# Two hybrid attention layers, an mLSTM-Hyena mixer and expert-choice MoE

A Trainium2 kernel in Tile, and a series of changes to it. Each change is traced through the code, then its result is given.

The kernel keeps 256 rows of width 1,024 in the SBUF tile x and runs two mixed layers, an mLSTM-Hyena mixer, a routed 16-expert feed-forward stage and a final norm on it. The mixer and layer projections split fp32 operands into high and low parts and multiply them on TensorE into PSUM; ScalarE and VectorE do most of the elementwise work and sync-queue DMAs stream the weights. Arena hands out tagged 2 KiB tiles, and in the expert stage the free arena tags, old weight and activation buffers and two extra pools become a ring of weight slots. Each expert multiplies 32 gathered rows by gate and up weights, then by down weights, and a matmul with the scaled one-hot matrix gives the rows that VectorE adds into x. Tile generates every semaphore, and a tile gets its slot at its first write, once the earlier holder has had its last access.

## The inputs

The reference program's inputs, by name, type and shape:

~~~text
x: float32 [1, 256, 1024]
norm1_g: float32 [2, 1024]
w_in: float32 [2, 1024, 7680]
attn_q_norm_g: float32 [2, 64]
attn_k_norm_g: float32 [2, 64]
attn_sinks: float32 [2, 8]
w_attn_o: float32 [2, 512, 1024]
rwkv_shift_mu: float32 [2, 1792]
rwkv_w0: float32 [2, 512]
rwkv_w2: float32 [2, 64, 512]
rwkv_a0: float32 [2, 512]
rwkv_a2: float32 [2, 64, 512]
rwkv_g2: float32 [2, 128, 512]
rwkv_k_k: float32 [2, 512]
rwkv_k_a: float32 [2, 512]
rwkv_r_k: float32 [2, 8, 64]
rwkv_lnx_g: float32 [2, 512]
rwkv_lnx_b: float32 [2, 512]
w_rwkv_o: float32 [2, 512, 1024]
w_ret_o: float32 [2, 512, 1024]
w_out: float32 [2, 1024, 1024]
norm2_g: float32 [2, 1024]
w_ffn_gate: float32 [2, 1024, 2816]
w_ffn_up: float32 [2, 1024, 2816]
w_ffn_down: float32 [2, 2816, 1024]
c_2: float32 [1, 1024]
w_ada_2: float32 [1, 1024, 6144]
b_ada_2: float32 [1, 6144]
g_mix_2: float32 [1, 1024]
w_in_2: float32 [1, 1024, 3600]
b_in_2: float32 [1, 3600]
conv_qk_w_2: float32 [1, 3, 1024]
conv_qk_b_2: float32 [1, 1024]
mlstm_norm_g_2: float32 [1, 512]
conv_hy_w_2: float32 [1, 3, 1536]
conv_hy_b_2: float32 [1, 1536]
hy_w1_2: float32 [1, 33, 64]
hy_b1_2: float32 [1, 64]
hy_w2_2: float32 [1, 64, 64]
hy_b2_2: float32 [1, 64]
hy_w3_2: float32 [1, 64, 2048]
hy_freq_2: float32 [1, 64]
hy_deltas_2: float32 [1, 2048]
hy_bias_2: float32 [1, 2, 512]
hyena_norm_g_2: float32 [1, 512]
w_out_2: float32 [1, 1024, 1024]
g_ffn_2: float32 [1, 1024]
w_router_2: float32 [1, 1024, 16]
w_gate_2: float32 [1, 16, 1024, 2048]
w_up_2: float32 [1, 16, 1024, 2048]
w_down_2: float32 [1, 16, 2048, 1024]
g_final_2: float32 [1024]
~~~

## The kernel

This version passes the check below. Parts that the changes do not touch are left out, as marked.

~~~python
import math
from contextlib import ExitStack
import concourse.bass as bass
import concourse.tile as tile
from concourse import mybir
from concourse._compat import with_exitstack
F32 = mybir.dt.float32
F32R = mybir.dt.float32r
I32 = mybir.dt.int32
AF = mybir.ActivationFunctionType
ALU = mybir.AluOpType
PSUM = bass.MemoryType.PSUM
MUL, ADD, SUB, MAX, MIN = ALU.mult, ALU.add, ALU.subtract, ALU.max, ALU.min
P = 128
T = 256
D = 1024
DEPTH = 2
DFF = 2816
EXP_NEG_HALF = math.exp(-0.5)
NEG_BIG = -1.0e30
class Cols:
    def __init__(self):
        self.off, self.n = {}, 0
    def add(self, name, width):
        self.off[name] = (self.n, width)
        self.n += width
    def __getitem__(self, name):
        return self.off[name]
def const_cols():
    c = Cols()
    for name, w in (("ident", 128), ("ones", 128), ("gmask", 4)):
        c.add(name, w)
    return c
def const1_cols():
    c = Cols()
    for name, w in (
        ("bones", 128), ("hsel", 64), ("hselT", 256), ("mra", 128), ("lvl", 320), ("m1", 64),
        ("i64", 64), ("scanm", 256), ("cos", 256), ("sin", 256), ("perm", 128), ("band", 256),
    ):
        c.add(name, w)
    return c
def layer_cols():
    c = Cols()
    for name, w in (
        ("n1", 8), ("n2", 8), ("mu", 14), ("w0", 4), ("a0", 4), ("kk", 4), ("ka", 4), ("rk", 4),
        ("lg", 4), ("lb", 4), ("qg", 1), ("kg", 1), ("sink", 8),
    ):
        c.add(name, w)
    return c
def block2_cols():
    c = Cols()
    for name, w in (
        ("gmix", 8), ("gffn", 8), ("c", 8), ("negt", 2), ("hy", 3), ("bg", 1), ("bhx", 12), ("chw", 36), ("chb", 12),
        ("bqk", 8), ("cqw", 24), ("cqb", 8), ("mng", 4), ("hng", 4), ("bo", 4), ("bada", 48),
    ):
        c.add(name, w)
    return c
def const2_cols():
    c = Cols()
    for name, w in (("triu", 128), ("tril", 128), ("mtriu", 128), ("mtril", 128), ("gsel", 128), ("gselT", 512), ("iota", 32)):
        c.add(name, w)
    return c
CC = const_cols()
C1 = const1_cols()
LC = layer_cols()
BC = block2_cols()
C2 = const2_cols()
class Arena:
    late = False
    def join(self, o):
        self.free += o.free
        self.of.update(o.of)
    def __init__(self, pool, n, pre="a"):
        self.pool, self.free, self.of, self.cnt, self.pre = pool, [f"{pre}{i}" for i in range(n)], {}, 0, pre
        self.low = n
    def get(self, shape=(P, 2, 256), dt=F32):
        tag = self.free.pop(-min(6, len(self.free)) if self.late else 0)
        self.low = min(self.low, len(self.free))
        self.cnt += 1
        t = self.pool.tile(list(shape), dt, tag=tag, name=f"{self.pre}t{self.cnt}")
        self.of[id(t)] = (t, tag)
        return t
    def put(self, *ts):
        for t in ts:
            _, tag = self.of.pop(id(t))
            self.free.append(tag)
class Core:
    def __init__(self, ctx, tc):
        self.ctx, self.tc, self.nc = ctx, tc, tc.nc
        self.n = 0
    def pool(self, name, bufs, ctx=None, **kw):
        return (ctx or self.ctx).enter_context(self.tc.tile_pool(name=name, bufs=bufs, reuse_waits="tile", **kw))
    def nm(self, s):
        self.n += 1
        return f"{s}{self.n}"
    def ps(self, shape, tag="mx", n="ps"):
        return getattr(self, tag).tile([P] + list(shape), F32, tag=tag, name=self.nm(n))
    def st(self, shape, tag, bufs=1, dt=F32):
        return self.sm.tile([P] + list(shape), dt, tag=tag, name=self.nm(tag), bufs=bufs)
    def k2(self, shape=(2, 256), dt=F32):
        return self.st(shape, "k2", 2, dt)
    def mm(self, out, lhsT, rhs, start, stop, **kw):
        self.nc.tensor.matmul(out, lhsT, rhs, start=start, stop=stop, skip_group_check=True, **kw)
    def tr(self, out, in_):
        n = in_.shape[0]
        self.nc.tensor.transpose(out, in_, self.ident[0:n, 0:n])
    def act(self, out, in_, f, **kw):
        self.nc.scalar.activation(out, in_, f, **kw)
    def cp(self, out, in_):
        self.nc.scalar.copy(out, in_)
    def vcp(self, out, in_):
        self.nc.vector.tensor_copy(out, in_)
    def tt(self, out, a, b, op):
        self.nc.vector.tensor_tensor(out, a, b, op)
    def ts(self, out, a, s1, s2, op0, op1=None):
        if op1 is None:
            self.nc.vector.tensor_scalar(out, a, s1, None, op0=op0)
        else:
            self.nc.vector.tensor_scalar(out, a, s1, s2, op0=op0, op1=op1)
    def stt(self, out, a, s, b, op0, op1):
        self.nc.vector.scalar_tensor_tensor(out, a, s, b, op0=op0, op1=op1)
    def split(self, hi, lo, src):
        self.cp(hi, src)
        self.tt(lo, src, hi.bitcast(F32), SUB)
    def rsqrt_cols(self, out, x, t, h):
        v = self.nc.vector
        n = x.shape[-1]
        v.tensor_scalar(t.bitcast(I32), x.bitcast(I32), 1, None, op0=ALU.logical_shift_right)
        v.tensor_scalar(out.bitcast(I32), t.bitcast(I32), -1.0, float(0x5F3759DF), op0=MUL, op1=ADD)
        self.ts(h, x, -0.5, None, MUL)
        for _ in range(3):
            for i in range(n):
                c = slice(i, i + 1)
                self.stt(t[:, c], out[:, c], out[:, c], h[:, c], MUL, MUL)
            self.stt(out, t, 1.5, out, ADD, MUL)
    def rsqrt(self, out, x, t):
        v = self.nc.vector
        v.tensor_scalar(t.bitcast(I32), x.bitcast(I32), 1, None, op0=ALU.logical_shift_right)
        v.tensor_scalar(out.bitcast(I32), t.bitcast(I32), -1.0, float(0x5F3759DF), op0=MUL, op1=ADD)
        for _ in range(3):
            self.tt(t, out, out, MUL)
            self.stt(t, t, -0.5, x, MUL, MUL)
            self.stt(out, t, 1.5, out, ADD, MUL)
    def group_rstd(self, sqs, sel, scale, eps, clamp=None, tag="mx"):
        ps = self.ps([64], tag, "ss")
        for n, (b, s) in enumerate(sqs):
            for g in range(4):
                self.mm(ps[32 * g:32 * g + 32, :], sel[:, b * 32:b * 32 + 32], s[:, 64 * g:64 * g + 64],
                        n == 0, n == len(sqs) - 1)
        x, t, r = (self.st([64], tag + n, 2) for n in ("gx", "gt", "gr"))
        if clamp is None:
            self.ts(x[:], ps[:], scale, eps, MUL, ADD)
        else:
            self.ts(x[:], ps[:], clamp, None, MAX)
        self.rsqrt(r[:], x[:], t[:])
# ... lines 156 to 159 left out
    def group_bc(self, out, ex, selT, b):
        self.mm(out, selT[:, b * 128:b * 128 + 128], ex[:].rearrange("p a b -> p (a b)"), True, True)
    def wload(self, src, a):
        raw = self.rawp.tile([P, 1024], F32, tag="raw", name=self.nm("raw"))
        n = 1
        for s in src.shape[1:]:
            n *= s
        self.nc.sync.dma_start(raw[:, :n].rearrange("p (a b) -> p a b", a=a), src)
        return self.wsplit(raw, n)
    def wsplit(self, raw, n=1024):
        hi = self.whp.tile([P, 1024], F32R, tag="whi", name=self.nm("whi"))
        lo = self.whp.tile([P, 1024], F32R, tag="wlo", name=self.nm("wlo"))
        self.split(hi[:, :n], lo[:, :n], raw[:, :n])
        return hi, lo
    def cols(self, w, c0, ncol=256):
        return lambda h: self.wload(w[:, 4 * h:4 * h + 4, c0:c0 + ncol], 4)
    def proj_cm(self, load, H, ncol=256):
        nb = ncol // 128
# ... lines 178 to 182 left out
                for k4 in range(4):
                    k = h * 4 + k4
                    sl = slice(k4 * ncol + b * 128, k4 * ncol + b * 128 + 128)
                    for i, (wi, hj) in enumerate(((0, 0), (0, 1), (1, 0))):
                        self.mm(ps[:, b, :], w[wi][:, sl], H[hj][:, k, :], first, h == 1 and k4 == 3 and i == 2)
                        first = False
        return ps
    def proj_tm(self, load, H):
        ps = self.ps([2, 256], "pj", "pj")
        for h in range(2):
            self.tm_half(load(h), H, h, ps)
        return ps
    def tm_half(self, w, H, h, ps):
        for i in range(2):
            for k4 in range(4):
                k = h * 4 + k4
                for n, (wi, hj) in enumerate(((0, 0), (0, 1), (1, 0))):
                    self.mm(ps[:, i, :], H[hj][:, k, i * 128:i * 128 + 128], w[wi][:, k4 * 256:k4 * 256 + 256],
                            h == 0 and i == 0 and k4 == 0 and n == 0, h == 1 and k4 == 3 and n == 2)
    def ring(self, src, a):
        col = []
        slot = self.rg.pop(0)
        self.rg.append(slot)
        for pool, tag, w in slot:
            c, m = 512 * len(col), 2048 // a
            t = pool.tile([P, w], F32, tag=tag, name=self.nm("ring"))
            if w >= m:
                self.nc.sync.dma_start(t[:].rearrange("p (a b) -> p a b", b=m), src[:, c // m:(c + w) // m, :])
            else:
                self.nc.sync.dma_start(t[:], src[:, c // m, c % m:c % m + w])
            col += [t[:, o:o + 512] for o in range(0, w, 512)]
        return col
    def arena_ring(self, tags):
        f = [(self.A.pool, t, 512) for t in tags]
        self.rg += [f[n:n + 4] for n in range(0, len(f) - 3, 4)]
    def row_rstd(self, x, junk):
        ss, t, r, h2 = self.st([4], "ss", 2), self.st([2], "sst", 2), self.st([2], "ssr", 2), self.st([2], "ssh", 2)
        s2 = self.st([2], "ss2", 2)
        for i in range(2):
            for h in range(2):
                self.act(junk(i, h), x[:, i, h * 512:h * 512 + 512], AF.Square, accum_out=ss[:, 2 * i + h:2 * i + h + 1])
        sv = ss[:].rearrange("p (i h) -> p i h", i=2)
        self.tt(s2[:].unsqueeze(2), sv[:, :, 0:1], sv[:, :, 1:2], ADD)
        self.ts(s2[:], s2[:], 1.0 / D, 1e-6, MUL, ADD)
        self.rsqrt_cols(r[:], s2[:], t[:], h2[:])
        return r
    def norm_rows(self, x):
        xn = [[self.A.get((P, 512)) for _ in range(2)] for _ in range(2)]
        r = self.row_rstd(x, lambda i, h: xn[i][h][:])
        for h in range(2):
            for i in range(2):
                self.ts(xn[i][h][:], x[:, i, h * 512:h * 512 + 512], r[:, i:i + 1], None, MUL)
        return xn
    def norm_T(self, x, gain, bias=None, tag="mx"):
        xn = self.norm_rows(x)
        hi = self.hp.tile([P, 8, T], F32R, tag="hTh", name=self.nm("hTh"))
        lo = self.hp.tile([P, 8, T], F32R, tag="hTl", name=self.nm("hTl"))
        for k2 in range(4):
# ... lines 241 to 245 left out
            for kk in range(2):
                k = k2 * 2 + kk
                if bias is None:
                    self.act(hi[:, k, :], ps[:, kk, :], AF.Copy, scale=gain[:, k:k + 1])
                    self.stt(lo[:, k, :], ps[:, kk, :], gain[:, k:k + 1], hi[:, k, :].bitcast(F32), MUL, SUB)
                else:
                    tmp = self.st([256], "hb", 2)
                    self.ts(tmp[:], ps[:, kk, :], gain[:, k:k + 1], bias[:, k:k + 1], MUL, ADD)
# ... lines 254 to 256 left out
def fl(t):
    return t[:].rearrange("p a b -> p (a b)")
BC3 = lambda ap, n: ap.unsqueeze(1).to_broadcast([P, n, ap.shape[-1]])
def rwkv_unit(K, pv, wl, u, z, zw, lw, sg, tap):
    A, nc = K.R, K.nc
    zr, zk, zv = z
    lp = lambda n: K.lp(pv, n)[:, 2 * u:2 * u + 2]
    c8 = lambda t: t[:].rearrange("p b (c t) -> p (b c) t", c=4)
    cq = lambda t: t[:].rearrange("p b (m q t) -> p (b m) q t", m=2, q=2)
    hw = K.st([4], "hw", 2)
    K.ts(hw[:, 0:2], lp("w0"), 0.5, None, MUL)
# ... lines 268 to 274 left out
    for c in range(2):
        K.act(ld[:, c, :], ps[:, c, :], AF.Tanh, scale=0.5, bias=hw[:, c:c + 1])
        K.act(tha[:, c, :], pa[:, c, :], AF.Tanh, scale=0.5, bias=hw[:, 2 + c:3 + c])
    K.ts(ld[:], ld[:], 1.0, -0.5 * EXP_NEG_HALF, ADD, MUL)
    cum = A.get()
    for c in range(2):
        nc.vector.tensor_tensor_scan(cum[:, c, :], K.c1("scanm"), ld[:, c, :], 0.0, op0=MUL, op1=ADD)
    A.put(ld)
    G = K.st([8, 65], "gpad", 2)
    nc.vector.memset(G[:, :, 0:1], 1.0)
    K.act(G[:, :, 1:65], c8(cum), AF.Exp)
    gi = A.get()
    K.act(gi[:], cum[:], AF.Exp, scale=-1.0)
    A.put(cum)
    kn, sq = A.get(), A.get()
    for c in range(2):
        K.act(sq[:, c, :], zk[:, c, :], AF.Square, scale=lp("kk")[:, c:c + 1])
    ex = K.group_rstd([(c, sq[:, c, :]) for c in range(2)], K.c1("hsel"), 1.0, 0.0, clamp=1e-24, tag="rx")
    A.put(sq)
# ... lines 294 to 305 left out
    KB, RA = K.st([4, 2, 128], "KB"), K.st([8, 128], "RA", 2)
    half = lambda s: slice(64 * s, 64 * s + 64)
    bh = A.get()
    K.stt(bh[:], tha[:], 1.0, kn[:], ADD, MUL)
# ... lines 310 to 320 left out
    SC = [[A.get((P, 4, 128)) for _ in range(2)] for _ in range(2)]
    X, Y = K.st([8, 64], "iX", 2), K.st([8, 64], "iY")
    flat = lambda t: t[:].rearrange("p a b -> p (a b)")
    for q in range(2):
        for p in range(2):
# ... lines 326 to 332 left out
    VW = [A.get((P, 2, 4, 64)) for _ in range(2)]
# ... lines 334 to 340 left out
    KT = [A.get((P, 3, 128)) for _ in range(2)]
# ... lines 342 to 346 left out
    K.tt(X[:], X[:], BC3(K.c1("i64"), 8), ADD)
    nc.vector.transpose(flat(Y), flat(X))
    tiles = [(4 * p + bm, half(1 - q), SC[p][q][half(1 - q), bm, 64:128])
             for p in range(2) for bm in range(4) for q in range(2)]
    for lv in range(5):
# ... lines 352 to 360 left out
        if lv < 4:
            Y = K.st([8, 64], "iY")
            nc.vector.transpose(flat(Y), flat(X))
    mv = A.get((P, 2, 4, 64))
    ps = K.ps([2, 4, 64], "rx", n="mv")
# ... lines 366 to 369 left out
    K.cp(mv[:], ps[:])
    yp = K.ps([2, 256], "ac", "yp")
    S = None
    for c in range(4):
        m, q = c // 2, c % 2
        br = half(1 - q)
        if S is None:
            U = mv[br, m]
        else:
            Ut = K.st([4, 64], "uu", 2)
            U = Ut[br]
# ... lines 381 to 395 left out
        if c < 3:
# ... lines 397 to 401 left out
            if S is None:
                for b in range(2):
                    K.ts(Sn[:, b, :], ps[:, b, :], gc[b], None, MUL)
            else:
                for b in range(2):
                    K.act(S[:, b, :], S[:, b, :], AF.Copy, scale=gc[b])
                    K.stt(Sn[:, b, :], ps[:, b, :], gc[b], S[:, b, :], MUL, ADD)
            S = Sn
# ... lines 410 to 442 left out
def rotate(K, t):
    ps = K.ps([2, 256], n="sw")
    for c in range(2):
        K.mm(ps[:, c, :], K.c1("perm"), t[:, c, :], True, True)
    K.tt(t[:], t[:], BC3(K.c1("cos"), 2), MUL)
    tm = K.k2()
    K.tt(tm[:], ps[:], BC3(K.c1("sin"), 2), MUL)
    K.tt(t[:], t[:], tm[:], ADD)
# ... lines 451 to 550 left out
def layer(K, l, x, W, tap, mid, low, side):
    A, nc = K.A, K.nc
    pv = K.pvp.tile([P, LC.n], F32, tag="pv", name=K.nm("pv"))
    nc.sync.dma_start(pv[:], W["lpar"][l])
    wl = K.pvp.tile([P, 1024], F32, tag="wl", name=K.nm("wl"))
# ... lines 556 to 559 left out
    H = K.norm_T(x, K.lp(pv, "n1"))
# ... lines 561 to 564 left out
    def shifted(c0, blk):
        dst = K.R.get()
        ps = K.proj_cm(cols(c0), H)
        for c in range(2):
            d, g = dst[:, c, :], blk + c
            K.act(d, ps[:, c, :], AF.Copy, scale=m1[:, g:g + 1])
            K.stt(d[:, 1:256], ps[:, c, 0:255], mu[:, g:g + 1], d[:, 1:256], MUL, ADD)
        return dst
# ... lines 573 to 585 left out
    def plain(c0):
        d = A.get()
        K.cp(d[:], K.proj_cm(cols(c0), H)[:])
        return d
    def silu2(c0):
        g = A.get()
        ps = K.proj_cm(cols(c0), H)
        K.act(g[:], ps[:], AF.Tanh, scale=0.5)
        K.stt(g[:], g[:], 1.0, ps[:], ADD, MUL)
        return g
# ... lines 596 to 602 left out
    def qload(u):
        def load(h):
            raw = K.rawp.tile([P, 1024], F32, tag="raw", name=K.nm("raw"))
            rv = raw[:].rearrange("p (k h c d) -> p k h c d", k=4, h=2, c=2)
            for c in range(2):
                for hh in range(2):
                    nc.sync.dma_start(rv[:, :, hh, c, :], wq[:, 4 * h:4 * h + 4, c, 2 * u + hh, :])
            return K.wsplit(raw)
        return load
# ... lines 612 to 620 left out
    for br, wn in ((2, "w_ret_o"), (0, "w_attn_o"), (1, "w_rwkv_o")):
# ... lines 622 to 632 left out
        for s in range(4):
            wsrc = W[wn][l][:, s * 256:s * 256 + 256]
            if br == 0:
                raw = K.rawp.tile([P, 1024], F32, tag="raw", name=K.nm("raw"))
# ... lines 637 to 660 left out
    M = (K.hp.tile([P, 8, T], F32R, tag="hTh", name=K.nm("mTh")),
         K.hp.tile([P, 8, T], F32R, tag="hTl", name=K.nm("mTl")))
# ... lines 663 to 679 left out
    NF = DFF // 256
    def down(f, h):
        for c in range(2):
            w = K.wload(wd[:, 2 * f + c:2 * f + c + 1, :], 1)
            for i in range(2):
                for n in range(2):
                    for q, (wi, hj) in enumerate(((0, 0), (0, 1), (1, 0))):
                        K.mm(acc[2 * i + n][:], h[hj][:, c, i * 128:i * 128 + 128],
                             w[wi][:, n * 512:n * 512 + 512], f == 0 and c == 0 and q == 0,
                             f == NF - 1 and c == 1 and q == 2)
# ... lines 690 to 711 left out
def ada_steps(K, W, mc):
    nc = K.nc
    wa = W["w_ada"].rearrange("(k p) n -> p k n", p=P)
    for n in range(12):
        acc = K.adp.tile([P, 512], F32, tag="aac", name=K.nm("aac"), bufs=2)
        for k in range(8):
            raw = K.adp.tile([P, 512], F32, tag="ara", name=K.nm("ara"), bufs=3)
# ... lines 719 to 731 left out
def row_bc(K, mc, m, out, tag):
    for h in range(2):
        ps = K.ps([512], tag, "mr")
        for q in range(4):
            k = 8 * m + 4 * h + q
            K.mm(ps[:, q * 128:q * 128 + 128], mc[:, k:k + 1].to_broadcast([P, P]), K.ident, True, True)
        K.cp(out[h], ps[:])
# ... lines 739 to 751 left out
def hyena_spectra(K, W, out):
# ... lines 753 to 769 left out
    F = [K.R.get((P, 4, 128)) for _ in range(2)]
# ... lines 771 to 774 left out
    for o in range(2):
# ... lines 776 to 794 left out
        def product(lhs, rhs):
            ps = K.ps([512], tag="rx", n="sp")
            for tt in range(2):
                K.mm(ps[:], lhs(tt), rhs[tt][:], tt == 0, tt == 1)
            return ps
        yield
        Q = []
# ... lines 802 to 807 left out
        R = []
# ... lines 809 to 816 left out
def conv3(K, ps, dst, bias, w, cb):
    u = K.st([258], "cu", 3)
    K.nc.gpsimd.memset(u[:, 0:1], 0.0)
    K.nc.gpsimd.memset(u[:, 257:258], 0.0)
    K.act(u[:, 1:257], ps, AF.Identity, bias=bias)
    K.act(dst, u[:, 1:257], AF.Identity, bias=cb, scale=w(1))
    K.stt(dst, u[:, 0:256], w(0), dst, MUL, ADD)
    K.stt(dst, u[:, 2:258], w(2), dst, MUL, ADD)
def mlstm(K, q, k, vx, sgo, gT, tap):
# ... lines 826 to 856 left out
    M = K.st([3, 384], "mrow")
# ... lines 858 to 879 left out
    for h in range(4):
        E = K.ps([2, 256], "ac", "E")
        K.mm(E[:], K.c("ident")[0:4, h:h + 1].to_broadcast([4, P]), nM[0:4].rearrange("p d t -> p (d t)"), True, True)
        S = K.ps([2, 256], "ac", "S")
# ... lines 884 to 943 left out
def hyena_conv(K, u, spec, F):
    A = K.A
# ... lines 946 to 961 left out
def mixer2(K, x, W, mc, gt1, spectra, steps, route, tap):
# ... lines 963 to 966 left out
    H = K.norm_T(x, sv, mc[:, 0:8])
    for _ in steps:
        pass
    F = spectra[2]
# ... lines 971 to 976 left out
    for g in range(2):
        for s in range(2):
            ps = K.proj_cm(cols(g * 512 + s * 256), H)
            t = A.get()
            for c in range(2):
                blk = g * 4 + 2 * s + c
                conv3(K, ps[:, c, :], t[:, c, :], p2("bqk")[:, blk:blk + 1],
                      lambda j: p2("cqw")[:, j * 8 + blk:j * 8 + blk + 1], p2("cqb")[:, blk:blk + 1])
            th = A.get()
            K.act(th[:], t[:], AF.Tanh, scale=0.5)
            K.stt(t[:], th[:], 1.0, t[:], ADD, MUL)
            A.put(th)
            qk.append(t)
    vx = K.st([2, 4, 130], "vx")
    nc.vector.memset(vx[:, :, :, 128:130], 1.0)
    bv = K.st([512], "bv")
    nc.sync.dma_start(bv[:], W["bv"].to_broadcast([P, 512]))
# ... lines 994 to 1001 left out
    for s in range(2):
        t = A.get()
        ps = K.proj_cm(cols(1536 + s * 256), H)
        for c in range(2):
            b = 2 * s + c
            K.act(t[:, c, :], ps[:, c, :], AF.Tanh, scale=0.5, bias=hb[:, b:b + 1])
        K.ts(t[:], t[:], 0.5, 0.5, MUL, ADD)
        sgo.append(t)
# ... lines 1010 to 1012 left out
    for g, nm in ((2, "z"), (0, "x1"), (1, "x2")):
        hyo[nm] = []
        for s in range(2):
            t = A.get()
            ps = K.proj_cm(cols(2064 + g * 512 + s * 256), H)
            for c in range(2):
                blk = g * 4 + 2 * s + c
                conv3(K, ps[:, c, :], t[:, c, :], p2("bhx")[:, blk:blk + 1],
                      lambda j: p2("chw")[:, j * 12 + blk:j * 12 + blk + 1], p2("chb")[:, blk:blk + 1])
            hyo[nm].append(t)
    tok = {}
# ... lines 1024 to 1031 left out
    CI = [A.get(), A.get()]
    for i in range(2):
        nc.sync.dma_start(fl(CI[i]), W["dfti"][:, i * 512:i * 512 + 512])
    Y = hyena_conv(K, tok["z"], spectra[0], F)
# ... lines 1036 to 1042 left out
    A.put(*tok["x1"], *Y)
    A.late = True
    Y = hyena_conv(K, z1, spectra[1], F)
    A.put(*z1, *spectra[1], *F)
    ym = []
    sqs = []
    for b2 in range(2):
# ... lines 1050 to 1055 left out
        K.tt(z2[:], ps[:], hyo["x2"][b2][:], MUL)
        K.act(sq[:], z2[:], AF.Square)
        ym.append(z2)
        sqs.append(sq)
# ... lines 1060 to 1069 left out
    M = (K.hp.tile([P, 8, T], F32R, tag="hTh", name=K.nm("mTh")),
         K.hp.tile([P, 8, T], F32R, tag="hTl", name=K.nm("mTl")))
# ... lines 1072 to 1074 left out
    wo = W["w_out2"].rearrange("(k p) n -> p k n", p=P)
    pso = [K.ps([2, 256], t, "wo") for t in ("pj", "pj", "ac", "ac")]
    for h in range(2):
        for s in range(4):
            K.tm_half(K.cols(wo, s * 256)(h), M, h, pso[s])
    for s in range(4):
        tm = A.get()
        K.tt(tm[:], pso[s][:], BC3(gt1[s // 2][:, (s % 2) * 256:(s % 2) * 256 + 256], 2), MUL)
        xs = x[:, :, s * 256:s * 256 + 256]
        K.tt(xs, xs, tm[:], ADD)
        A.put(tm)
        route.add(s)
    tap("x2_mid", fl(x))
class Router:
    def __init__(self, K, x, W, mc):
        self.K, self.x = K, x
        self.sv = K.pp.tile([P, 8], F32, tag="sv2", name="sv2")
# ... lines 1092 to 1100 left out
        K.cp(self.lb[:], ps[:])
        self.ss = K.st([2, 4], "rss")
        self.lg, self.xp = None, []
    def split(self, s):
        hi, lo = self.K.A.get(dt=F32R), self.K.A.get(dt=F32R)
        self.K.split(hi[:], lo[:], self.x[:, :, s * 256:s * 256 + 256])
        self.xp.append((hi, lo))
    def add(self, s):
        K = self.K
        if s:
            self.split(s - 1)
        if self.lg is None:
            self.lg = K.ps([2, 16], "rx", "lg")
        xT, junk = K.A.get(), K.A.get()
        ps = K.ps([2, 256], n="tp")
        for kk in range(2):
# ... lines 1117 to 1120 left out
        for i in range(2):
            K.act(junk[:, i, :], self.x[:, i, s * 256:s * 256 + 256], AF.Square, accum_out=self.ss[:, i, s:s + 1])
        for i in range(2):
            for kk in range(2):
                K.mm(self.lg[:, i, :], xT[:, kk, i * 128:i * 128 + 128], self.wsv[:, 2 * s + kk, :],
                     s == 0 and i == 0 and kk == 0, s == 3 and kk == 1)
        K.A.put(xT, junk)
    def logits(self):
        K = self.K
        s2, t, r, h2 = K.st([2], "rs2"), K.st([2], "rst"), K.st([2], "rsr"), K.st([2], "rsh")
        K.nc.vector.tensor_reduce(s2[:], self.ss[:], axis=mybir.AxisListType.X, op=ADD)
        K.ts(s2[:], s2[:], 1.0 / D, 1e-6, MUL, ADD)
        K.rsqrt_cols(r[:], s2[:], t[:], h2[:])
        lg = K.st([2, 16], "lgs")
        for i in range(2):
            K.stt(lg[:, i, :], self.lg[:, i, :], r[:, i:i + 1], self.lb[:], MUL, ADD)
        return r, lg
def moe_route(K, x, W, route, tap):
# ... lines 1139 to 1143 left out
    af, m, s = K.st([2, 16], "aff"), K.st([2], "am"), K.st([2], "as")
    nc.vector.tensor_reduce(m[:], lg[:], axis=mybir.AxisListType.X, op=MAX, negate=True)
    for i in range(2):
        K.act(af[:, i, :], lg[:, i, :], AF.Exp, bias=m[:, i:i + 1], accum_out=s[:, i:i + 1])
    nc.vector.reciprocal(s[:], s[:])
    K.tt(af[:], af[:], s[:].unsqueeze(2).to_broadcast([P, 2, 16]), MUL)
    ps = K.ps([256], n="aT")
    for i in range(2):
        K.tr(ps[0:16, i * 128:i * 128 + 128], af[:, i, :])
    aT, wk, sel, cs = (K.st([256], n) for n in ("lw", "sg", "sk", "cs"))
    K.cp(aT[0:16, :], ps[0:16, :])
    m8 = K.st([8], "m8")
    cur = aT
    for r in range(4):
        nc.vector.max(out=m8[0:16, :], in_=cur[0:16, :])
        nc.vector.match_replace(out=wk[0:16, :], in_to_replace=m8[0:16, :], in_values=cur[0:16, :], imm_value=-1.0)
        cur = wk
    K.ts(sel[0:16, :], wk[0:16, :], 0.0, None, ALU.is_lt)
    nc.vector.memset(aT[0:16, :], 1.0)
    nc.vector.tensor_tensor_scan(cs[0:16, :], aT[0:16, :], sel[0:16, :], 0.0, op0=MUL, op1=ADD)
    K.tt(cs[0:16, :], cs[0:16, :], sel[0:16, :], MUL)
    ps = K.ps([2, 16], n="sT")
    for i in range(2):
        K.tr(ps[:, i, :], cs[0:16, i * 128:i * 128 + 128])
    si = K.st([2, 16], "si")
    K.cp(si[:], ps[:])
    route.split(3)
    xp = route.xp
    one = [[A.get((P, 8, 32), F32R) for _ in range(2)] for _ in range(2)]
    xsT = [K.mp.tile([P, 8, 8, 32], F32, tag=f"xsT{g}", name=f"xsT{g}") for g in range(2)]
    og = K.mp.tile([P, 2, 16, 32], F32, tag="og", name="og")
    rg = [A.get((P, 8, 32)) for _ in range(2)]
    def places(g):
        for i in range(2):
            K.tt(one[g][i][:], si[:, i, 8 * g:8 * g + 8].unsqueeze(2).to_broadcast([P, 8, 32]), BC3(io[:], 8), ALU.is_equal)
        ps = K.ps([8, 32], "ac", "rg")
        for i in range(2):
            K.mm(ps[:], rs[:, i:i + 1].to_broadcast([P, P]), one[g][i][:].bitcast(F32), i == 0, i == 1)
        K.cp(rg[g][:], ps[:])
    def gather(g, pool, tag):
        for k in range(8):
            ps = pool.tile([P, 8, 32], F32, tag=tag, name=K.nm("xs"))
            for i in range(2):
                for n, xs in enumerate(xp[k // 2]):
                    K.mm(ps[:], xs[:, i, (k % 2) * 128:(k % 2) * 128 + 128], one[g][i][:], i == 0 and n == 0,
                         i == 1 and n == 1)
            K.tt(xsT[g][:, k], ps[:], rg[g][:], MUL)
            K.act(xsT[g][:, k], xsT[g][:, k], AF.Identity, scale=sv[:, k:k + 1], bias=sb[:, k:k + 1])
    places(0)
    gather(0, K.ac, "ac")
    places(1)
    for g in range(2):
        for i in range(2):
            K.tt(og[:, i, 8 * g:8 * g + 8], one[g][i][:].bitcast(F32),
                 af[:, i, 8 * g:8 * g + 8].unsqueeze(2).to_broadcast([P, 8, 32]), MUL)
    def rest():
        gather(1, K.et, "et")
        free = len(A.free)
        for t in xp + one + [rg]:
            A.put(*t)
        return A.free[free:]
    return xsT, og, rest
def moe(K, x, W, xsT, og, rest, gt2, mc, gfin, tap):
    nc = K.nc
    wgs, wus, wds = W["w_gate"], W["w_up"], W["w_down"]
    for e in range(16):
        if e == 1:
            K.arena_ring(rest())
        if e == 4:
            for h in range(2):
                nc.sync.dma_start(gfin[h][:], W["gfin"][:, h * 512:h * 512 + 512].to_broadcast([P, 512]))
        pg = K.eg.tile([P, 512], F32, tag="eg", name=K.nm("eg"))
        pu = K.eg.tile([P, 512], F32, tag="eg", name=K.nm("eu"))
        for ps, w in ((pg, wgs), (pu, wus)):
            wv = w[e].rearrange("(k p) n -> p k n", p=P)
            for k in range(8):
                raw = K.ring(wv[:, k:k + 1, :], 1)
                for j in range(4):
                    K.mm(ps[32 * j:32 * j + 32, :], xsT[e // 8][:, k, e % 8, :], raw[j], k == 0, k == 7)
        if e == 0:
            row_bc(K, mc, 5, [g[:] for g in gt2], "eo")
        th = K.es.tile([P, 512], F32, tag="eth", name=K.nm("eth"), bufs=1)
        K.act(th[:], pg[:], AF.Tanh, scale=0.5)
        K.stt(th[:], th[:], 1.0, pg[:], ADD, MUL)
        K.stt(th[:], th[:], 0.5, pu[:], MUL, MUL)
        pt = K.et.tile([P, 4, 128], F32, tag="et", name=K.nm("et"))
        for b in range(4):
            K.tr(pt[:, b, :], th[:, b * 128:b * 128 + 128])
        hT = K.es.tile([P, 4, 128], F32, tag="ehT", name=K.nm("ehT"), bufs=1)
        K.cp(hT[:], pt[:])
        pt = K.et.tile([P, 2, 128], F32, tag="et", name=K.nm("et"))
        for i in range(2):
            g4 = K.es.tile([P, 4, 32], F32, tag="eg4", name=K.nm("eg4"))
            nc.gpsimd.tensor_copy(g4[:], og[:, i, e, :].unsqueeze(1).to_broadcast([P, 4, 32]))
            K.tr(pt[:, i, :], g4[:].rearrange("p a b -> p (a b)"))
        sc = K.es.tile([P, 2, 128], F32, tag="esc", name=K.nm("esc"))
        K.cp(sc[:], pt[:])
        wv = wds[e].rearrange("(j b p) n -> p b j n", j=4, b=4)
        pd = [K.ed.tile([P, 512], F32, tag="ed", name=K.nm("ed")) for _ in range(2)]
        y = K.es.tile([P, 2, 512], F32, tag="ey", name=K.nm("ey"), bufs=1)
        for n in range(2):
            for b in range(4):
                raw = K.ring(wv[:, b, :, n * 512:n * 512 + 512], 4)
                for j in range(4):
                    K.mm(pd[n][32 * j:32 * j + 32, :], hT[:, b, 32 * j:32 * j + 32], raw[j], b == 0, b == 3)
            K.tt(y[:, n, :], pd[n][:], gt2[n][:], MUL)
            for i in range(2):
                ps = K.eo.tile([P, 512], F32, tag="eo", name=K.nm("eo"))
                K.mm(ps[:], sc[:, i, :], y[:, n, :], True, True)
                xs = x[:, i, n * 512:n * 512 + 512]
                K.tt(xs, xs, ps[:], ADD)
def finish(K, x, junk, gfin, out):
    nc = K.nc
    xs = lambda i, h: x[:, i, h * 512:h * 512 + 512]
    ss, s2, t, r, h2 = K.st([2, 2], "ss"), K.st([2], "ss2"), K.st([2], "sst"), K.st([2], "ssr"), K.st([2], "ssh")
    for h in range(2):
        for i in range(2):
            K.act(junk[h][:], xs(i, h), AF.Square, accum_out=ss[:, i, h:h + 1])
            nc.gpsimd.tensor_tensor(xs(i, h), xs(i, h), gfin[h][:], op=MUL)
    nc.vector.tensor_reduce(s2[:], ss[:], axis=mybir.AxisListType.X, op=ADD)
    K.ts(s2[:], s2[:], 1.0 / D, 1e-6, MUL, ADD)
    K.rsqrt_cols(r[:], s2[:], t[:], h2[:])
    ov = out[0].rearrange("(i p) d -> p i d", p=P)
    for i in range(2):
        for h in range(2):
            if h:
                K.act(xs(i, h), xs(i, h), AF.Copy, scale=r[:, i:i + 1])
            else:
                K.ts(xs(i, h), xs(i, h), r[:, i:i + 1], None, MUL)
            nc.sync.dma_start(ov[:, i, h * 512:h * 512 + 512], xs(i, h))
NA1 = 18
NR1 = 16
NA2 = 30
NRING = 3
NRING2 = 2
NRAW = 4
NWH = 3
def model(tc, W, out, taps=None):
    with ExitStack() as ctx:
        K = Core(ctx, tc)
        nc = tc.nc
        taps = taps or {}
        def tap(n, v):
            if n in taps:
                nc.sync.dma_start(taps[n], v)
        cpl = K.pool("const", 1)
        K.pp = cpl
        cst = cpl.tile([P, CC.n], F32, tag="cst", name="cst")
        x = cpl.tile([P, 2, D], F32, tag="x", name="x")
        p2 = cpl.tile([P, BC.n], F32, tag="p2", name="p2")
        nc.sync.dma_start(x[:], W["x"][0].rearrange("(i p) d -> p i d", p=P))
        nc.sync.dma_start(cst[:], W["cst"])
        nc.sync.dma_start(p2[:], W["p2"])
        col = lambda t, C: (lambda n: t[:, C[n][0]:C[n][0] + C[n][1]])
        K.c, K.p2 = col(cst, CC), col(p2, BC)
        K.lp = lambda pv, n: col(pv, LC)(n)
        K.ident = K.c("ident")
        K.dec = W["dec"]
        pc = ctx.enter_context(ExitStack())
        K.pj, K.mx, K.rx, K.ac = (K.pool(n, 2, pc, space=PSUM) for n in ("pj", "mx", "rx", "ac"))
        mc = cpl.tile([P, 48], F32, tag="mc", name="mc")
        K.hp, K.rawp, K.whp = K.pool("hp", 1), K.pool("rawp", NRAW), K.pool("whp", NWH)
        ap = K.pool("arena", 1)
        K.A, K.R = Arena(ap, NA1), Arena(ap, NR1, "r")
        with ExitStack() as c1:
            K.sm = K.pool("sm", 1, c1)
            K.pvp = K.pool("pvp", 1, c1)
            K.adp = K.pool("adp", 1, c1)
            ct1 = K.st([C1.n], "cst1")
            nc.sync.dma_start(ct1[:], W["cst1"])
            K.c1 = col(ct1, C1)
            ada = ada_steps(K, W, mc)
            spectra = []
            steps = hyena_spectra(K, W, spectra)
            layer(K, 0, x, W, tap, lambda: next(ada), lambda: None, lambda: next(ada))
            layer(K, 1, x, W, tap, lambda: next(steps), lambda: next(steps), lambda: next(ada))
            next(ada)
        K.A.join(K.R)
        K.R = K.A
        rg = K.pool("rg", 1, side="right")
        with ExitStack() as c1:
            rt = K.sm = K.pool("rt", 1, c1)
            route = Router(K, x, W, mc)
            with ExitStack() as c2:
                K.sm = K.pool("sm2", 1, c2)
                ct2 = K.st([C2.n], "cst2")
                nc.sync.dma_start(ct2[:], W["cst2"])
                K.c2 = col(ct2, C2)
                gt1 = [K.A.get((P, 512)) for _ in range(2)]
                row_bc(K, mc, 2, [g[:] for g in gt1], "mx")
                mixer2(K, x, W, mc, gt1, spectra, steps, route, tap)
                K.A.put(*gt1)
            K.sm = rt
            K.mp = K.pool("mp", 1, side="right")
            xsT, og, rest = moe_route(K, x, W, route, tap)
        pc.close()
        with ExitStack() as c3:
            K.eg, K.et, K.ed, K.eo = (K.pool(n, 2, c3, space=PSUM) for n in ("eg", "et", "ed", "eo"))
            K.sm, K.es = K.pool("sm4", 1, c3), K.pool("es", 2, c3)
            rg2 = K.pool("rg2", 1, c3)
            gt2, gfin = ([K.A.get((P, 512)) for _ in range(2)] for _ in range(2))
            h = [(K.rawp, "raw", 1024)] * NRAW + [(K.whp, t, 1024) for t in ("whi", "wlo")] * NWH
            K.rg = [[(rg, f"rg{n}", 2048)] for n in range(NRING)]
            K.rg += [h[n:n + 2] for n in range(0, len(h) - 1, 2)] + [[(K.hp, t, 2048)] for t in ("hTh", "hTl")]
            K.arena_ring(K.A.free)
            K.rg += [[(rg2, f"rg{n}", 2048)] for n in range(NRING2)]
            moe(K, x, W, xsT, og, rest, gt2, mc, gfin, tap)
            finish(K, x, gt2, gfin, out)
def const_array():
    import numpy as np
    a, a1 = np.zeros((P, CC.n), np.float32), np.zeros((P, C1.n), np.float32)
    def put(name, v):
        t, c = (a, CC) if name in CC.off else (a1, C1)
        o, w = c[name]
        t[:, o:o + w] = np.asarray(v, np.float64).reshape(P, w).astype(np.float32)
# ... lines 1359 to 1361 left out
    put("ones", np.ones((P, P)))
    hs, hT = np.zeros((P, 2, 32)), np.zeros((P, 2, P))
    for b in range(2):
        for q in range(2):
            hs[64 * q:64 * q + 64, b, 2 * b + q] = 1
            for g in range(4):
                hT[32 * g + 2 * b + q, b, 64 * q:64 * q + 64] = 1
    put("hsel", hs)
    put("hselT", hT)
    put("gmask", p[:, None] // 32 == np.arange(4)[None, :])
    s, t = (p % 64)[:, None], np.arange(64)[None, :]
# ... lines 1373 to 1401 left out
    def cols(name, v):
        o, w = LC[name]
        a[:, :, o:o + w] = np.asarray(v).reshape(DEPTH, w, P).transpose(0, 2, 1)
# ... lines 1405 to 1417 left out
def const2_arrays():
# ... lines 1419 to 1434 left out
    sinn[:, 0], cosn[:, 0] = nyq, nyq
    lay = lambda m: m.reshape(2, P, -1).transpose(1, 0, 2)
    dft = np.concatenate([lay(cos), lay(sinn)], 2).reshape(P, 1024)
    dftx = np.concatenate([lay(cosn[:, 0:128]), lay(sin[:, 0:128])], 2).reshape(P, 512)
# ... lines 1439 to 1450 left out
def block2_array(inp, negt):
    import numpy as np
    a = np.zeros((P, BC.n), np.float32)
    g = lambda n: np.asarray(inp[n + "_2"])
    def cols(name, v):
        o, w = BC[name]
        a[:, o:o + w] = np.asarray(v).reshape(w, P).T
# ... lines 1458 to 1496 left out
def kernel(**inputs):
# ... lines 1498 to 1503 left out
    for n, a in host.items():
        feed[f"in_{n}_dram"] = a
        W[n] = nc.dram_tensor(f"in_{n}_dram", a.shape, mybir.dt.from_np(a.dtype), kind="ExternalInput").ap()
    out = nc.dram_tensor("out_0_dram", (1, T, D), F32, kind="ExternalOutput").ap()
# ... lines 1508 to 1512 left out
~~~

## The check

Each version is built for the chip and then run in the instruction-level simulator with its race detector on. The run must end, and the outputs must be finite and agree with the reference within bounds. A version can fail by a data race (a PSUM bank conflict among them), a semaphore race, a deadlock, NaN or inf, wrong values, a read of memory that it has not written, or a refusal by the build. The simulator fills memory that was never written with NaN and refuses most reads of bytes that still belong to an earlier tile. Tile gives a tile its slot at its first write; tiles of one tag take their slots in the order in which the code first writes them, while other ready work may be reordered; a deadlock over slots is found when the kernel is built.

## Change 1, to the kernel above

~~~diff
--- before.py
+++ after.py
@@ -204,12 +204,14 @@
         slot = self.rg.pop(0)
         self.rg.append(slot)
         for pool, tag, w in slot:
-            c, m = 512 * len(col), 2048 // a
+            c = 512 * len(col)
             t = pool.tile([P, w], F32, tag=tag, name=self.nm("ring"))
-            if w >= m:
-                self.nc.sync.dma_start(t[:].rearrange("p (a b) -> p a b", b=m), src[:, c // m:(c + w) // m, :])
+            if w == 2048 or a == 1:
+                s = src if w == 2048 else src[:, :, c:c + w]
+                self.nc.sync.dma_start(t[:].rearrange("p (a b) -> p a b", a=a), s)
             else:
-                self.nc.sync.dma_start(t[:], src[:, c // m, c % m:c % m + w])
+                o = c % 1024
+                self.nc.sync.dma_start(t[:], src[:, c // 1024, o:o + w])
             col += [t[:, o:o + 512] for o in range(0, w, 512)]
         return col
     def arena_ring(self, tags):
@@ -1173,14 +1175,13 @@
     xsT = [K.mp.tile([P, 8, 8, 32], F32, tag=f"xsT{g}", name=f"xsT{g}") for g in range(2)]
     og = K.mp.tile([P, 2, 16, 32], F32, tag="og", name="og")
     rg = [A.get((P, 8, 32)) for _ in range(2)]
-    def places(g):
+    def gather(g, pool, tag):
         for i in range(2):
             K.tt(one[g][i][:], si[:, i, 8 * g:8 * g + 8].unsqueeze(2).to_broadcast([P, 8, 32]), BC3(io[:], 8), ALU.is_equal)
-        ps = K.ps([8, 32], "ac", "rg")
+        ps = pool.tile([P, 8, 32], F32, tag=tag, name=K.nm("rg"))
         for i in range(2):
             K.mm(ps[:], rs[:, i:i + 1].to_broadcast([P, P]), one[g][i][:].bitcast(F32), i == 0, i == 1)
         K.cp(rg[g][:], ps[:])
-    def gather(g, pool, tag):
         for k in range(8):
             ps = pool.tile([P, 8, 32], F32, tag=tag, name=K.nm("xs"))
             for i in range(2):
@@ -1189,13 +1190,10 @@
                          i == 1 and n == 1)
             K.tt(xsT[g][:, k], ps[:], rg[g][:], MUL)
             K.act(xsT[g][:, k], xsT[g][:, k], AF.Identity, scale=sv[:, k:k + 1], bias=sb[:, k:k + 1])
-    places(0)
-    gather(0, K.ac, "ac")
-    places(1)
-    for g in range(2):
         for i in range(2):
             K.tt(og[:, i, 8 * g:8 * g + 8], one[g][i][:].bitcast(F32),
                  af[:, i, 8 * g:8 * g + 8].unsqueeze(2).to_broadcast([P, 8, 32]), MUL)
+    gather(0, K.ac, "ac")
     def rest():
         gather(1, K.et, "et")
         free = len(A.free)
@@ -1240,13 +1238,16 @@
         K.cp(sc[:], pt[:])
         wv = wds[e].rearrange("(j b p) n -> p b j n", j=4, b=4)
         pd = [K.ed.tile([P, 512], F32, tag="ed", name=K.nm("ed")) for _ in range(2)]
+        for b in range(4):
+            raws = [K.ring(wv[:, b, 2 * j2:2 * j2 + 2, :], 2) for j2 in range(2)]
+            for n in range(2):
+                for j in range(4):
+                    K.mm(pd[n][32 * j:32 * j + 32, :], hT[:, b, 32 * j:32 * j + 32],
+                         raws[j // 2][2 * (j % 2) + n], b == 0, b == 3)
         y = K.es.tile([P, 2, 512], F32, tag="ey", name=K.nm("ey"), bufs=1)
         for n in range(2):
-            for b in range(4):
-                raw = K.ring(wv[:, b, :, n * 512:n * 512 + 512], 4)
-                for j in range(4):
-                    K.mm(pd[n][32 * j:32 * j + 32, :], hT[:, b, 32 * j:32 * j + 32], raw[j], b == 0, b == 3)
             K.tt(y[:, n, :], pd[n][:], gt2[n][:], MUL)
+        for n in range(2):
             for i in range(2):
                 ps = K.eo.tile([P, 512], F32, tag="eo", name=K.nm("eo"))
                 K.mm(ps[:], sc[:, i, :], y[:, n, :], True, True)
@@ -1255,21 +1256,11 @@
 def finish(K, x, junk, gfin, out):
     nc = K.nc
     xs = lambda i, h: x[:, i, h * 512:h * 512 + 512]
-    ss, s2, t, r, h2 = K.st([2, 2], "ss"), K.st([2], "ss2"), K.st([2], "sst"), K.st([2], "ssr"), K.st([2], "ssh")
-    for h in range(2):
-        for i in range(2):
-            K.act(junk[h][:], xs(i, h), AF.Square, accum_out=ss[:, i, h:h + 1])
-            nc.gpsimd.tensor_tensor(xs(i, h), xs(i, h), gfin[h][:], op=MUL)
-    nc.vector.tensor_reduce(s2[:], ss[:], axis=mybir.AxisListType.X, op=ADD)
-    K.ts(s2[:], s2[:], 1.0 / D, 1e-6, MUL, ADD)
-    K.rsqrt_cols(r[:], s2[:], t[:], h2[:])
+    r = K.row_rstd(x, lambda i, h: junk[h][:])
     ov = out[0].rearrange("(i p) d -> p i d", p=P)
     for i in range(2):
         for h in range(2):
-            if h:
-                K.act(xs(i, h), xs(i, h), AF.Copy, scale=r[:, i:i + 1])
-            else:
-                K.ts(xs(i, h), xs(i, h), r[:, i:i + 1], None, MUL)
+            K.stt(xs(i, h), xs(i, h), r[:, i:i + 1], gfin[h][:], MUL, MUL)
             nc.sync.dma_start(ov[:, i, h * 512:h * 512 + 512], xs(i, h))
 NA1 = 18
 NR1 = 16
~~~

The change moves the placement work and the og products into gather, feeds the down projection two full-width rows per ring call, and has finish use row_rstd with one fused scale. Two things are to be checked: whether si, af, rs and io still hold their bytes when rest() runs gather(1), and whether raws[j // 2][2 * (j % 2) + n] is row j, half n at every slot width.

`K.sm = rt` stands before `moe_route`, so `af`, `si`, and the row factors and `lg` that `logits` makes with `K.st`, are rt tiles. rt closes when the `c1` block ends. sm4 and es open on the room it gave back, and a tile there waits for the last access to the rt tile beneath it. `rest()` runs at `e == 1`, so `gather(1, K.et, "et")` reads `rs` after expert 0's code, in a matmul into an et tile.

The et tag has two slots, and expert 0's two `pt` tiles come first. The first is written from `th`, es's first tile. `th` waits for room held by `rs`; `rs` waits for gather's matmul; that waits for the third et tile; that waits for `pt`, and `pt` for `th`. Meanwhile `pg` and `pu` keep both eg slots, and `xp` keeps its arena tags.

With `a` of 2, a 2,048-wide slot holds both rows, 1,024-wide tiles one row each, and 512-wide tiles rows 0, 0, 1, 1. Index `2 * (j % 2) + n` fits all three. The circle alone stops the build.

Verdict: it deadlocks.

Result: the version deadlocked.

~~~text
DeadlockException: Deadlock detected!
Tile ring2154_15404 (needed by I-15405, InstDMACopy from kernel.py::214) is waiting for a slot of tag 'r5' of pool 'arena' (bufs=1); all of that tag's slots are held by at241_14719.
Tile ring2155_15406 (needed by I-15407, InstDMACopy from kernel.py::214) is waiting for a slot of tag 'a4' of pool 'arena' (bufs=1); all of that tag's slots are held by at242_14720.
Tile ring2156_15408 (needed by I-15409, InstDMACopy from kernel.py::214) is waiting for a slot of tag 'r15' of pool 'arena' (bufs=1); all of that tag's slots are held by at246_14740.
Tile ring2157_15410 (needed by I-15411, InstDMACopy from kernel.py::214) is waiting for a slot of tag 'r10' of pool 'arena' (bufs=1); all of that tag's slots are held by at247_14741.
[cut]
~~~

## Change 2, to the kernel above

~~~diff
--- before.py
+++ after.py
@@ -74,7 +74,7 @@
         self.pool, self.free, self.of, self.cnt, self.pre = pool, [f"{pre}{i}" for i in range(n)], {}, 0, pre
         self.low = n
     def get(self, shape=(P, 2, 256), dt=F32):
-        tag = self.free.pop(-min(6, len(self.free)) if self.late else 0)
+        tag = self.free.pop(-1 if self.late else 0)
         self.low = min(self.low, len(self.free))
         self.cnt += 1
         t = self.pool.tile(list(shape), dt, tag=tag, name=f"{self.pre}t{self.cnt}")
~~~

The change makes Arena.get, once late is set, take the most recently returned tag instead of one up to six from the end. Two things are to be checked: whether every tile passed to A.put has its last access in the code before the next tile of that tag is first written, and whether gt2, gfin and the arena_ring tags stay disjoint from those of xp, one and rg until rest().

`put` appends a tag to `free` and `get` pops one, so the index only picks which free tag is used; -1 picks the last one returned that is still free. In the last loop of `mixer2` that is the tag of `tm`, whose last access, `K.tt(xs, xs, tm[:], ADD)`, stands before `A.put(tm)`. `route.add(s)` then gives that tag to `xT` when s is 0 and to `hi` in `split` when s is 1 to 3. `xT` and `junk` are put after the logit matmuls, `gt1` after `mixer2` returns, and `z1`, `spectra[1]` and `F` after `hyena_conv`. At each of these puts, the next tile's first write waits only for accesses ahead of it in the code.

`xp` has 8 tags, `one` 4 and `rg` 2; they go back inside `rest()`, after `gather(1, K.et, "et")`. `gt2` and `gfin` pop four others before `K.arena_ring(K.A.free)` copies the remaining tags into ring slots. `moe` and `finish` call no `get`. `A.free[free:]` is exactly the 14 tags just put, of which `arena_ring` makes three slots of four. The three sets share no tag before that.

Verdict: it passes the check.

Result: the version passed the check.

## Change 3, to the kernel above

~~~diff
--- before.py
+++ after.py
@@ -204,12 +204,14 @@
         slot = self.rg.pop(0)
         self.rg.append(slot)
         for pool, tag, w in slot:
-            c, m = 512 * len(col), 2048 // a
+            c = 512 * len(col)
             t = pool.tile([P, w], F32, tag=tag, name=self.nm("ring"))
-            if w >= m:
-                self.nc.sync.dma_start(t[:].rearrange("p (a b) -> p a b", b=m), src[:, c // m:(c + w) // m, :])
+            if w == 2048 or a == 1:
+                s = src if w == 2048 else src[:, :, c:c + w]
+                self.nc.sync.dma_start(t[:].rearrange("p (a b) -> p a b", a=a), s)
             else:
-                self.nc.sync.dma_start(t[:], src[:, c // m, c % m:c % m + w])
+                o = c % 1024
+                self.nc.sync.dma_start(t[:], src[:, c // 1024, o:o + w])
             col += [t[:, o:o + 512] for o in range(0, w, 512)]
         return col
     def arena_ring(self, tags):
@@ -1240,13 +1242,16 @@
         K.cp(sc[:], pt[:])
         wv = wds[e].rearrange("(j b p) n -> p b j n", j=4, b=4)
         pd = [K.ed.tile([P, 512], F32, tag="ed", name=K.nm("ed")) for _ in range(2)]
+        for b in range(4):
+            raws = [K.ring(wv[:, b, 2 * j2:2 * j2 + 2, :], 2) for j2 in range(2)]
+            for n in range(2):
+                for j in range(4):
+                    K.mm(pd[n][32 * j:32 * j + 32, :], hT[:, b, 32 * j:32 * j + 32],
+                         raws[j // 2][2 * (j % 2) + n], b == 0, b == 3)
         y = K.es.tile([P, 2, 512], F32, tag="ey", name=K.nm("ey"), bufs=1)
         for n in range(2):
-            for b in range(4):
-                raw = K.ring(wv[:, b, :, n * 512:n * 512 + 512], 4)
-                for j in range(4):
-                    K.mm(pd[n][32 * j:32 * j + 32, :], hT[:, b, 32 * j:32 * j + 32], raw[j], b == 0, b == 3)
             K.tt(y[:, n, :], pd[n][:], gt2[n][:], MUL)
+        for n in range(2):
             for i in range(2):
                 ps = K.eo.tile([P, 512], F32, tag="eo", name=K.nm("eo"))
                 K.mm(ps[:], sc[:, i, :], y[:, n, :], True, True)
@@ -1266,10 +1271,7 @@
     ov = out[0].rearrange("(i p) d -> p i d", p=P)
     for i in range(2):
         for h in range(2):
-            if h:
-                K.act(xs(i, h), xs(i, h), AF.Copy, scale=r[:, i:i + 1])
-            else:
-                K.ts(xs(i, h), xs(i, h), r[:, i:i + 1], None, MUL)
+            K.stt(xs(i, h), xs(i, h), r[:, i:i + 1], gfin[h][:], MUL, MUL)
             nc.sync.dma_start(ov[:, i, h * 512:h * 512 + 512], xs(i, h))
 NA1 = 18
 NR1 = 16
~~~

The change feeds the down projection two full-width rows per ring call, with new slot indexing in ring, and puts gfin into the last scaling of finish. Two things are to be checked: whether raws[j // 2][2 * (j % 2) + n] is row j, half n at every slot width, and whether each element of x is multiplied by gfin exactly once across all of finish.

Each call passes `wv[:, b, 2 * j2:2 * j2 + 2, :]`, two rows of 1,024 columns. With w of 2,048 the tile is viewed as 2 by 1,024 and takes both rows. With w of 1,024, `c // 1024` is 0 and then 1 and `o` is 0, so each tile takes one row. With w of 512, c runs over 0, 512, 1024 and 1536, which are rows 0, 0, 1, 1 at columns 0, 512, 0, 512. Column block 2 × row + half is the same at every width, so `raws[j // 2][2 * (j % 2) + n]` is row j, half n.

In `finish` the first loop is untouched. For each i and h it takes the squares of x and then runs `nc.gpsimd.tensor_tensor(xs(i, h), xs(i, h), gfin[h][:], op=MUL)`, which leaves x·gfin in x. The last loop now runs `K.stt(xs(i, h), xs(i, h), r[:, i:i + 1], gfin[h][:], MUL, MUL)` on those bytes, and Tile orders it after the GpSimd write.

The sums were taken before the first product, so r is right. Each stored element is x·r·gfin², too large by one factor of gfin.

Verdict: it gives wrong values.

Result: the version gave wrong values.

~~~text
output 0 (1, 256, 1024): relative error 7.006e+00 (under 2e-2 is asked for); farthest at (0, 250, 570): -592.51806640625 for -74.09468078613281
~~~

## Change 4, to the kernel above

~~~diff
--- before.py
+++ after.py
@@ -204,12 +204,14 @@
         slot = self.rg.pop(0)
         self.rg.append(slot)
         for pool, tag, w in slot:
-            c, m = 512 * len(col), 2048 // a
+            c = 512 * len(col)
             t = pool.tile([P, w], F32, tag=tag, name=self.nm("ring"))
-            if w >= m:
-                self.nc.sync.dma_start(t[:].rearrange("p (a b) -> p a b", b=m), src[:, c // m:(c + w) // m, :])
+            if w == 2048 or a == 1:
+                s = src if w == 2048 else src[:, :, c:c + w]
+                self.nc.sync.dma_start(t[:].rearrange("p (a b) -> p a b", a=a), s)
             else:
-                self.nc.sync.dma_start(t[:], src[:, c // m, c % m:c % m + w])
+                o = c % 1024
+                self.nc.sync.dma_start(t[:], src[:, c // 1024, o:o + w])
             col += [t[:, o:o + 512] for o in range(0, w, 512)]
         return col
     def arena_ring(self, tags):
@@ -1173,14 +1175,13 @@
     xsT = [K.mp.tile([P, 8, 8, 32], F32, tag=f"xsT{g}", name=f"xsT{g}") for g in range(2)]
     og = K.mp.tile([P, 2, 16, 32], F32, tag="og", name="og")
     rg = [A.get((P, 8, 32)) for _ in range(2)]
-    def places(g):
+    def gather(g, pool, tag):
         for i in range(2):
             K.tt(one[g][i][:], si[:, i, 8 * g:8 * g + 8].unsqueeze(2).to_broadcast([P, 8, 32]), BC3(io[:], 8), ALU.is_equal)
-        ps = K.ps([8, 32], "ac", "rg")
+        ps = pool.tile([P, 8, 32], F32, tag=tag, name=K.nm("rg"))
         for i in range(2):
             K.mm(ps[:], rs[:, i:i + 1].to_broadcast([P, P]), one[g][i][:].bitcast(F32), i == 0, i == 1)
         K.cp(rg[g][:], ps[:])
-    def gather(g, pool, tag):
         for k in range(8):
             ps = pool.tile([P, 8, 32], F32, tag=tag, name=K.nm("xs"))
             for i in range(2):
@@ -1189,10 +1190,6 @@
                          i == 1 and n == 1)
             K.tt(xsT[g][:, k], ps[:], rg[g][:], MUL)
             K.act(xsT[g][:, k], xsT[g][:, k], AF.Identity, scale=sv[:, k:k + 1], bias=sb[:, k:k + 1])
-    places(0)
-    gather(0, K.ac, "ac")
-    places(1)
-    for g in range(2):
         for i in range(2):
             K.tt(og[:, i, 8 * g:8 * g + 8], one[g][i][:].bitcast(F32),
                  af[:, i, 8 * g:8 * g + 8].unsqueeze(2).to_broadcast([P, 8, 32]), MUL)
@@ -1240,13 +1237,16 @@
         K.cp(sc[:], pt[:])
         wv = wds[e].rearrange("(j b p) n -> p b j n", j=4, b=4)
         pd = [K.ed.tile([P, 512], F32, tag="ed", name=K.nm("ed")) for _ in range(2)]
+        for b in range(4):
+            raws = [K.ring(wv[:, b, 2 * j2:2 * j2 + 2, :], 2) for j2 in range(2)]
+            for n in range(2):
+                for j in range(4):
+                    K.mm(pd[n][32 * j:32 * j + 32, :], hT[:, b, 32 * j:32 * j + 32],
+                         raws[j // 2][2 * (j % 2) + n], b == 0, b == 3)
         y = K.es.tile([P, 2, 512], F32, tag="ey", name=K.nm("ey"), bufs=1)
         for n in range(2):
-            for b in range(4):
-                raw = K.ring(wv[:, b, :, n * 512:n * 512 + 512], 4)
-                for j in range(4):
-                    K.mm(pd[n][32 * j:32 * j + 32, :], hT[:, b, 32 * j:32 * j + 32], raw[j], b == 0, b == 3)
             K.tt(y[:, n, :], pd[n][:], gt2[n][:], MUL)
+        for n in range(2):
             for i in range(2):
                 ps = K.eo.tile([P, 512], F32, tag="eo", name=K.nm("eo"))
                 K.mm(ps[:], sc[:, i, :], y[:, n, :], True, True)
@@ -1255,21 +1255,11 @@
 def finish(K, x, junk, gfin, out):
     nc = K.nc
     xs = lambda i, h: x[:, i, h * 512:h * 512 + 512]
-    ss, s2, t, r, h2 = K.st([2, 2], "ss"), K.st([2], "ss2"), K.st([2], "sst"), K.st([2], "ssr"), K.st([2], "ssh")
-    for h in range(2):
-        for i in range(2):
-            K.act(junk[h][:], xs(i, h), AF.Square, accum_out=ss[:, i, h:h + 1])
-            nc.gpsimd.tensor_tensor(xs(i, h), xs(i, h), gfin[h][:], op=MUL)
-    nc.vector.tensor_reduce(s2[:], ss[:], axis=mybir.AxisListType.X, op=ADD)
-    K.ts(s2[:], s2[:], 1.0 / D, 1e-6, MUL, ADD)
-    K.rsqrt_cols(r[:], s2[:], t[:], h2[:])
+    r = K.row_rstd(x, lambda i, h: junk[h][:])
     ov = out[0].rearrange("(i p) d -> p i d", p=P)
     for i in range(2):
         for h in range(2):
-            if h:
-                K.act(xs(i, h), xs(i, h), AF.Copy, scale=r[:, i:i + 1])
-            else:
-                K.ts(xs(i, h), xs(i, h), r[:, i:i + 1], None, MUL)
+            K.stt(xs(i, h), xs(i, h), r[:, i:i + 1], gfin[h][:], MUL, MUL)
             nc.sync.dma_start(ov[:, i, h * 512:h * 512 + 512], xs(i, h))
 NA1 = 18
 NR1 = 16
~~~

The change folds places and the og products into gather, edits its call sites, feeds the down projection two-row ring loads, and rewrites finish around row_rstd. Two things are to be checked: whether xsT[0] and the first half of og are written before expert 0 reads them, and whether si, af, rs and io are still allocated when rest() calls gather(1).

`rest` holds the only call of `gather` left, with g of 1. It fills `xsT[1]` and `og[:, i, 8:16]`. Experts 0 to 7 read `xsT[e // 8]`, which is `xsT[0]`, and `og[:, i, e, :]` below 8, and nothing writes either. That is a real fault, a read of memory that was not written.

`af` and `si` come from `K.st` while `K.sm` is rt, as do the factors that `logits` makes. rt closes with `c1`, before `moe` starts, and es takes over its room. The call in `rest` stands at `e == 1`; its matmul on `rs` writes a `pool.tile` of tag et. Expert 0's two `pt` tiles precede that tile in the tag, and the first of them transposes `th`.

`th` is es's first tile and waits for bytes that `rs` holds. `rs` is held until gather's matmul; the matmul needs the third et tile, behind `pt`, behind `th`. Expert 0 never reads `pg` and `pu`, so both eg slots stay taken when expert 1 asks for one. No step of this circle can go first.

Verdict: it deadlocks.

Result: the version deadlocked.

~~~text
DeadlockException: Deadlock detected!
Tile eg2101_15186 (needed by I-15190, InstMatmult from kernel.py::103) is waiting for a slot of tag 'eg' of pool 'eg' (bufs=2); all of that tag's slots are held by eg2028_14883, eu2029_14884.
Tile ring2123_15260 (needed by I-15261, InstDMACopy from kernel.py::211) is waiting for a slot of tag 'rg0' of pool 'rg' (bufs=1); all of that tag's slots are held by ring2074_15049.
Tile ring2124_15266 (needed by I-15267, InstDMACopy from kernel.py::211) is waiting for a slot of tag 'rg1' of pool 'rg' (bufs=1); all of that tag's slots are held by ring2075_15051.
Tile ring2125_15272 (needed by I-15273, InstDMACopy from kernel.py::211) is waiting for a slot of tag 'rg2' of pool 'rg' (bufs=1); all of that tag's slots are held by ring2076_15061.
[cut]
~~~

## Change 5, to the kernel above

~~~diff
--- before.py
+++ after.py
@@ -1240,13 +1240,16 @@
         K.cp(sc[:], pt[:])
         wv = wds[e].rearrange("(j b p) n -> p b j n", j=4, b=4)
         pd = [K.ed.tile([P, 512], F32, tag="ed", name=K.nm("ed")) for _ in range(2)]
+        for b in range(4):
+            raws = [K.ring(wv[:, b, 2 * j2:2 * j2 + 2, :], 2) for j2 in range(2)]
+            for n in range(2):
+                for j in range(4):
+                    K.mm(pd[n][32 * j:32 * j + 32, :], hT[:, b, 32 * j:32 * j + 32],
+                         raws[j // 2][2 * (j % 2) + n], b == 0, b == 3)
         y = K.es.tile([P, 2, 512], F32, tag="ey", name=K.nm("ey"), bufs=1)
         for n in range(2):
-            for b in range(4):
-                raw = K.ring(wv[:, b, :, n * 512:n * 512 + 512], 4)
-                for j in range(4):
-                    K.mm(pd[n][32 * j:32 * j + 32, :], hT[:, b, 32 * j:32 * j + 32], raw[j], b == 0, b == 3)
             K.tt(y[:, n, :], pd[n][:], gt2[n][:], MUL)
+        for n in range(2):
             for i in range(2):
                 ps = K.eo.tile([P, 512], F32, tag="eo", name=K.nm("eo"))
                 K.mm(ps[:], sc[:, i, :], y[:, n, :], True, True)
@@ -1255,21 +1258,11 @@
 def finish(K, x, junk, gfin, out):
     nc = K.nc
     xs = lambda i, h: x[:, i, h * 512:h * 512 + 512]
-    ss, s2, t, r, h2 = K.st([2, 2], "ss"), K.st([2], "ss2"), K.st([2], "sst"), K.st([2], "ssr"), K.st([2], "ssh")
-    for h in range(2):
-        for i in range(2):
-            K.act(junk[h][:], xs(i, h), AF.Square, accum_out=ss[:, i, h:h + 1])
-            nc.gpsimd.tensor_tensor(xs(i, h), xs(i, h), gfin[h][:], op=MUL)
-    nc.vector.tensor_reduce(s2[:], ss[:], axis=mybir.AxisListType.X, op=ADD)
-    K.ts(s2[:], s2[:], 1.0 / D, 1e-6, MUL, ADD)
-    K.rsqrt_cols(r[:], s2[:], t[:], h2[:])
+    r = K.row_rstd(x, lambda i, h: junk[h][:])
     ov = out[0].rearrange("(i p) d -> p i d", p=P)
     for i in range(2):
         for h in range(2):
-            if h:
-                K.act(xs(i, h), xs(i, h), AF.Copy, scale=r[:, i:i + 1])
-            else:
-                K.ts(xs(i, h), xs(i, h), r[:, i:i + 1], None, MUL)
+            K.stt(xs(i, h), xs(i, h), r[:, i:i + 1], gfin[h][:], MUL, MUL)
             nc.sync.dma_start(ov[:, i, h * 512:h * 512 + 512], xs(i, h))
 NA1 = 18
 NR1 = 16
~~~

The change loads down-projection weights as two full-width rows per ring call, leaving ring as it is, and has finish use row_rstd and one fused multiply. Two things are to be checked: whether ring with a=2 places row j, half n at raws[j // 2][2 * (j % 2) + n] for slots of every width, and whether finish takes the row sums from unscaled x and applies gfin exactly once.

With `a` of 2, `ring` has m = 1,024. A 2,048-wide tile passes `w >= m` and takes `src[:, 0:2, :]`, both rows. A 1,024-wide tile takes row `c // m`, 0 and then 1. A 512-wide tile takes `src[:, c // m, c % m:c % m + w]`: rows 0, 0, 1, 1 at columns 0, 512, 0, 512. Block 2 × row + half holds at all three widths, so `raws[j // 2][2 * (j % 2) + n]` is row j, half n. Eight sums are now open together: n picks one of two 2 KiB `pd` banks and j picks 32 partitions. The Trainium skill's PSUM page says a starting matmul clears bits only in its own bank and quadrant, so no sum loses another's bits.

`row_rstd` only reads x: four Squares into `junk[h]` put their sums in `ss` columns 2i + h. Columns 0 and 1 make r for block 0, and columns 2 and 3 for block 1, with `1.0 / D` and 1e-6 as before. The GpSimd product is gone, so `K.stt(xs(i, h), xs(i, h), r[:, i:i + 1], gfin[h][:], MUL, MUL)` is the one use of gfin, loaded at `e == 4`.

Verdict: it passes the check.

Result: the version passed the check.
